# A change to a kernel

A Trainium2 kernel in raw Bass. Each change is traced through the code before it is run; then its result is given, and at the end why.

## The inputs

From the reference program:

~~~python
D_MODEL = 1024
BATCH = 1
SEQ = 512
DEPTH = 1
MLSTM_HEADS = 4
MLSTM_HEAD_DIM = D_MODEL // MLSTM_HEADS
MLSTM_WIDTH = MLSTM_HEADS * MLSTM_HEAD_DIM
MLSTM_CONV = 4
MLSTM_CHUNK = 128
ATTN_GROUPS = ((128, 1), (512, 4), (2048, 16))
ATTN_HEADS_PER_GROUP = 8
ATTN_HEAD_DIM = 64
ATTN_N_GROUPS = len(ATTN_GROUPS)
ATTN_HEADS = ATTN_N_GROUPS * ATTN_HEADS_PER_GROUP
ATTN_WIDTH = ATTN_HEADS * ATTN_HEAD_DIM
ATTN_OUT = ATTN_HEADS_PER_GROUP * ATTN_HEAD_DIM
ATTN_BLOCK = 128
N_BUCKETS = 32
MAX_DISTANCE = 2048
D_FF = -(-8 * D_MODEL // (3 * 256)) * 256
EPS = 1e-6
IN_SIZES = (MLSTM_WIDTH, MLSTM_WIDTH, MLSTM_WIDTH, 2 * MLSTM_HEADS, MLSTM_WIDTH,
            ATTN_WIDTH, ATTN_WIDTH, ATTN_WIDTH, 2 * D_MODEL)
IN_WIDTH = sum(IN_SIZES)
GLA_HEADS = 4
GLA_DK = 128
GLA_DV = 256
GLA_GATE_RANK = 16
GLA_TAU = 16.0
GLA_CHUNK = 64
NSA_HEADS = 8
NSA_GROUPS = 2
NSA_REP = NSA_HEADS // NSA_GROUPS
NSA_DH = 64
NSA_CMP_LEN = 32
NSA_CMP_STRIDE = 16
NSA_SLC_LEN = 64
def setup_inputs(seed=0):
    out = dict(first_inputs(seed))
    for name, value in second_inputs(seed + 1).items():
        if name != "x":
            out[name + "_2"] = value
    return out
def setup_inputs(seed=0):
    import zlib
    import numpy as np
    out = dict(_drawn_inputs(seed))
    spreads = {}
    factors = {'conv_b': 5.586, 'mlstm_norm_g': 4.632, 'nsa_cmp_pe_k_2': 29.98, 'norm_ffn_g': 3.435}
    for name, (base, spread) in spreads.items():
        noise = np.random.default_rng([zlib.crc32(name.encode()), seed]).standard_normal(out[name].shape)
        drawn = base * np.exp(spread * noise) if base else spread * noise
        out[name] = jnp.asarray(drawn.astype(out[name].dtype))
    for name, factor in factors.items():
        out[name] = (out[name] * factor).astype(out[name].dtype)
    return out
~~~

## The kernel

This version passes the check below. Parts that the changes do not touch are left out, as marked.

~~~python
import itertools
import numpy as np
import concourse.bass as bass
from concourse import mybir
from contextlib import ExitStack
D = 1024
S = 512
DFF = 2816
# ... lines 9 to 15 stand in the diff
FORM = (0, 2, 4, 6, 5, 3, 1)
LO_ON_POOL = ()
WARM_START = 9
EPS = 1e-6
# ... lines 20 to 35 left out
NCON = _at
# ... lines 37 to 42 left out
def unit_order():
    u = []
    def add(name, j, k0=0, k=8):
        u.append((name, j, k0, k))
# ... lines 47 to 53 stand in the diff
                if sfx not in PAIRED or t < PAIR_FROM:
                    add("gate" + sfx, t)
                    add("up" + sfx, t)
                elif t % 2 == 0:
                    for n in ("gate", "up"):
                        add(n + sfx, t)
                        add(n + sfx, t + 1)
                        for x in itertools.islice(behind, 1):
                            down(*x)
            for x in behind:
# ... lines 64 to 74 stand in the diff
            own = [own[x] for x in (0, 1, 4, 2, 3, 5)]
        for i, (n, j) in enumerate(own):
# ... lines 77 to 119 left out
UNITS = unit_order()
# ... lines 121 to 130 left out
def unit_of(name, j=0, k0=0):
    return AT[(name, j, k0)]
def turned_in(name):
    return 2 if name == "gk" else 1
def pair_start(i):
    name, j = UNITS[i][:2]
    if name[-1] == "2":
        return i - j % 2 if name in ("gate2", "up2") and "2" in PAIRED and j >= PAIR_FROM else None
    return i - j % 2 if name in ("gate", "up") and "" in PAIRED and j >= PAIR_FROM else None
def place_weights():
# ... lines 141 to 146 stand in the diff
        elif p == i:
            chunks = [((i, c), (h + c,), ("prod", i, c)) for c in range(7)]
        else:
            continue
        for key, at, reader in chunks:
# ... lines 152 to 158 left out
def place_raw():
    order, user, slot, before = list(range(NR)), {}, {}, {}
    for i, (name, j, k0, nk) in enumerate(UNITS):
# ... lines 162 to 175 left out
    def next(self, *name):
        self.n += self.by
        self.named(*name)
        return self.sem, self.by
    def named(self, *name):
        assert self.reached.setdefault(name, (self.sem, self.n)) == (self.sem, self.n), name
# ... lines 182 to 184 left out
    def wait_ge(self, sem, value):
        if sem is not None and self.passed.get(id(sem), 0) < value:
            self.passed[id(sem)] = value
            self.eng.wait_ge(sem, value)
# ... lines 189 to 191 left out
class Order:
    def __init__(self):
        self.ring, self.taken, self.turn = [0, 1, 2, 3], 0, 0
        self.holder, self.bank, self.before, self.later = {}, {}, {}, []
        self.turns_apart, self.fresh, self.steps = False, None, []
    def hold(self, bank, *key):
        self.bank[key], self.before[key] = bank, self.holder.get(bank)
        self.holder[bank] = key
    def sum_bank(self, *key):
        self.hold(self.ring[self.taken % len(self.ring)], *key)
        self.taken += 1
    def turn_bank(self, *key):
        self.hold(6 + self.turn % 2, *key)
        self.turn += 1
    def none(self, *a):
# ... lines 207 to 216 left out
    nsa_exp = few_exp = attention_exp = rest_yb = none
    few_scores = few_softmax = few_scale = few_turn = few_out = keep_yn = split_yn = rest_yn = none
    post_factor = post_norm = post_next = post_add = post_sum = behind_root = finish = none
# ... lines 220 to 226 stand in the diff
        self.total, self.q, self.acc, self.done = 4 * sum(isinstance(x, int) for x in self.work), 0, 0, 0
# ... lines 228 to 252 left out
    def drain(self, last=False):
# ... lines 254 to 323 left out
    if UNITS[i][0] in PARTS or UNITS[i][:1] + UNITS[i][2:3] == ("down", 16):
# ... lines 325 to 337 left out
def lead(e, a, norm, last=True):
# ... lines 339 to 413 left out
    for norm in ("n3", "n4"):
# ... lines 415 to 498 left out
    at = 9
# ... lines 500 to 542 left out
    at, e.turns_apart = unit_of("qa", 1), True
# ... lines 544 to 613 left out
def ffn(e, sfx, norm):
    e.enter_ffn(sfx)
    at = unit_of("gate" + sfx)
# ... lines 617 to 619 left out
    else:
        lead_post(e, at)
# ... lines 622 to 628 stand in the diff
    steps = []
    for i in range(at, end):
        nk, p = UNITS[i][3], pair_start(i)
        if p == i:
            steps += [("pair", i, c) for c in range(7)]
        elif p is None and nk == 6:
            steps.append(("unit", i, range(6)))
        elif p is None:
# ... lines 637 to 651 stand in the diff
    for n, (kind, i, x) in enumerate(steps):
        if kind == "pair":
# ... lines 654 to 672 left out
        while n_hi < len(chunks) and all(done[y] < n for y in W_BEFORE[chunks[n_hi]]):
            while n_add < min(n_hi + 2, len(chunks)):
                e.chunk_add(*chunks[n_add])
                n_add += 1
# ... lines 677 to 682 stand in the diff
        if kind == "unit":
# ... lines 684 to 700 left out
        e.chunk_lo(*y)
# ... lines 702 to 734 stand in the diff
    lead(e, at, "n3")
# ... lines 736 to 771 left out
    last = GLA_UNITS[3][2]
# ... lines 773 to 803 left out
    at = unit_of("mg")
# ... lines 805 to 905 left out
def build(nc, xT_d, wst_d, con_d, col_d, relb_d, oh_d, wa2_d, w1_d, w2_d, out_d, scr_d, mx_d):
# ... lines 907 to 911 left out
    AX = mybir.AxisListType.X
    with ExitStack() as ctx:
# ... lines 914 to 919 stand in the diff
        AL = sb("AL", [128, 8, 512], r32)
        RAW = sb("RAW", [128, NR, 1024])
        WH = sb("WH", [128, NW, 1024], r32)
        WL = sb("WL", [128, NW, 1024], r32)
# ... lines 924 to 927 left out
        PS = ctx.enter_context(nc.psum_tensor("PS", [128, 8, 512], f32))
        RB = sb("RB", [128, 512])[:, :]
        VT = sb("VT", [128, 512])
        GT = sb("GT", [128, 96])
        RC = sb("RC", [128, 16])
        reached = {}
        signals = []
        def signal(name, by=1):
            s = Signal(ctx.enter_context(nc.semaphore(name)), reached, by)
            signals.append(s)
            return s
        def at(*name):
            return reached[name] if counted else reached.get(name, (None, 0))
        counted = False
        unit_sum = signal("unit_sum")
        tokens_turned = signal("tokens_turned")
# ... lines 944 to 946 left out
        bank_read = signal("bank_read")
        pe_done = {n: signal("pe_" + n) for n in ("norm", "mlstm", "attn", "gla", "nsa")}
        act_done = {n: signal("act_" + n) for n in ("norm", "mlstm", "attn", "ffn", "gla", "nsa")}
        dve_done = {n: signal("dve_" + n) for n in ("norm", "mlstm", "attn", "ffn", "gla", "nsa")}
        pool_done = {n: signal("pool_" + n) for n in ("norm", "mlstm", "ffn", "gla")}
        raw_in = [signal(f"raw_in{i}", 16) for i in range(NR)]
        x_in = [signal(f"x_in{i}", 16) for i in range(5)]
        con_in, con_rest_in, col_in, table_in, vector_out = (
            signal(n, 16) for n in ("con_in", "con_rest_in", "col_in", "table_in", "vector_out"))
        max_out, max_in = signal("max_out", 16), [signal(f"max_in{h}", 16) for h in range(4)]
# ... lines 957 to 962 stand in the diff
        def col(name, j=0, p0=0, p1=128, n=1):
            return COL[p0:p1, COLS[name] + j:COLS[name] + j + n]
        def con(name, a=0, b=None, p0=0, p1=128):
            n = {"ident": 128, "big": 128, "mean": 1, "ba": 512, "bc": 124, "m01": 124, "glam": 128,
                 "unfold": 128, "strip": 4, "residue": 4}[name]
            return C[p0:p1, CON[name] + a:CON[name] + (n if b is None else b)]
        def ident(n=128):
            return con("ident", 0, n, 0, n)
# ... lines 971 to 973 left out
        def parts(a, *sizes):
            out = []
            for n in sizes:
                out.append(part(a, n))
                a += n
# ... lines 979 to 984 stand in the diff
            dims = [list(ap.ap[0])] + ([list(outer)] if outer else []) + [[-1, n]]
            return bass.AP(ap.tensor, ap.offset + start, dims)
        def wide(x, n):
            return bass.AP(x.tensor, x.offset, [list(x.ap[0]), [1, x.shape[1]], [0, n]])
        def spread_column(x, n=128):
            return bass.AP(x.tensor, x.offset, [list(x.ap[0]), [0, n]])
# ... lines 991 to 1006 left out
        ST = [stats[:, 48 * i:48 * i + 48].rearrange("p (x k b i) -> p x k b i", x=3, k=2, b=4) for i in range(2)]
# ... lines 1008 to 1041 left out
        OT2 = part(0, 4096).rearrange("p (j t) -> p j t", j=8)
        F2 = parts(0 if "2" in PAIRED else 5632, *[512] * 6)
        TF = part(18432, 1792)
        TH = {sfx: rounded(a, 7168) for sfx, a in (("", 0), ("2", 4096))}
        TL = {sfx: rounded(a, 7168) for sfx, a in (("", 7168), ("2", 11264))}
        def weight(X, i, k):
# ... lines 1048 to 1054 stand in the diff
        def raw(i):
            return RAW[:, R_SLOT[i], :]
# ... lines 1057 to 1062 left out
        def f_tiles(i):
            name, j = UNITS[i][:2]
            a = j // 8 * 8
            on_h = (name[-1] == "2") == (a == 8)
# ... lines 1067 to 1077 stand in the diff
        def moving(name, k0):
            if name in ("qm", "km", "vm", "if", "om", "qa", "ka", "va", "ga", "gb"):
# ... lines 1080 to 1095 left out
        def gate_tile(i):
            name, j, k0, nk = UNITS[i]
# ... lines 1098 to 1103 left out
            return ap.rearrange("p (r u) -> p u r", r=4)
        def by_time(ap):
# ... lines 1106 to 1115 stand in the diff
            if name == "n5":
                return SN3[:, 0, :]
            a, b, acc = SUMS[name]
            return acc if n == 0 else (a, b)[n % 2]
        def two_sums(norm):
            return (0, 7) if norm in ("n1", "post2") else (0,)
        def unit_tokens(i):
            name, j, k0, nk = UNITS[i]
# ... lines 1124 to 1134 left out
        class Sync(Order):
# ... lines 1136 to 1148 left out
            def load(s, i):
                name, j, k0, nk = UNITS[i]
# ... lines 1151 to 1158 left out
            def load_max(s, hs):
                sp.wait_ge(*at("max_out"))
                for h in hs:
# ... lines 1162 to 1166 left out
                    S.dma_start(MX[h], row).then_inc(*max_in[h].next("max", h))
            def enter_attention(s):
                sp.wait_ge(*at("vectors"))
                sp.wait_ge(*at("summed", 3, 3))
            def load_bias(s, hp):
                if hp > 1:
                    sp.wait_ge(*at("free", "qk", hp - 2, 3, 0))
                for i in (0, 1):
                    for g, a, n in ((2, 0, 128), (1, 128, 128), (0, 256, 256)):
                        src = bass.AP(scr_d.tensor, scr_d.offset + (g * 32 + 2 * hp + i) * 384, [[1, 128], [1, n]])
                        d = S.dma_start(BI[hp % 2][:, 512 * i + a:512 * i + a + n], src)
                        d.then_inc(*bias_in[hp % 2].next("bias", hp, i, g))
# ... lines 1179 to 1181 left out
            def enter_gla(s):
                sp.wait_ge(*at("free", "sum", unit_of("down", 0, 16)))
                for g in LS_ROWS[:3]:
                    S.dma_start(wa2[g:g + 16, :], wa2_d).then_inc(*wa2_in.next("wa2", g))
                S.dma_start(w2s, w2_d).then_inc(*w2_in.next("w2"))
            def compress_load(s):
# ... lines 1188 to 1201 stand in the diff
                for n in range(WARM_START):
                    T.matmul(PS[:, 7, 0:256], VT[:, 0:128], VT[:, 0:256], start=True, stop=True)
            def keep_warm(s, n):
                pe.wait_ge(*at("free", *s.holder[4]))
                for _ in range(n):
                    T.matmul(PS[:, 4, 0:256], ident(), con("ba", 0, 256), start=True, stop=True)
            def free(s, *key):
                if s.before[key]:
                    pe.wait_ge(*at("free", *s.before[key]))
            def products(s, i, ks):
                name, j, k0, nk = UNITS[i]
                XH, XL, x = moving(name, k0)
                out = PS[:, s.bank["sum", i], :]
                for k in ks:
                    wh, wl = weight(WH, i, k), weight(WL, i, k)
                    if k == 0:
                        s.free("sum", i)
                        pe.wait_ge(*at("lo", i))
                    pe.wait_ge(*at(x, "lo", k))
# ... lines 1221 to 1225 left out
            def hi_products(s, i, k):
                name, j, k0, nk = UNITS[i]
# ... lines 1228 to 1235 left out
            def lo_products(s, i, k):
                name, j, k0, nk = UNITS[i]
# ... lines 1238 to 1240 left out
            def pair_products(s, sfx, i, c):
# ... lines 1242 to 1250 left out
                for m in range(4):
# ... lines 1252 to 1254 left out
                    xh, xl = TH[sfx][:, x:x + 256], TL[sfx][:, x:x + 256]
# ... lines 1256 to 1259 left out
            def fold(s, norm):
# ... lines 1261 to 1269 left out
                t.then_inc(*pe_done["norm"].next("folded", norm))
            def mean(s, norm):
                b, ns = s.bank["mean", norm], two_sums(norm)
                s.free("mean", norm)
                pe.wait_ge(*at("con"))
                for n in ns:
                    pe.wait_ge(*(at("sq", norm, 7) if n else at("acc", norm, 6 if len(ns) > 1 else 7)))
                    t = T.matmul(PS[:, b, :], spread_column(con("mean", 0, 1)), sums(norm, n), start=n == 0,
                                 stop=n == ns[-1])
                t.then_inc(*pe_done["norm"].next("mean", norm))
            def spread(s, norm, what="spread", c=0, root=None):
                b = s.bank[what, norm]
                s.free(what, norm)
                pe.wait_ge(*at("con"))
                pe.wait_ge(*at(*(root or ("root", norm))))
                for q in range(4):
                    t = T.matmul(PS[:, b, q * 128:(q + 1) * 128], spread_column(RC[:, c + q:c + q + 1]), ident(),
                                 start=True, stop=True)
# ... lines 1288 to 1330 stand in the diff
                    return
# ... lines 1332 to 1337 left out
                else:
                    src, dst = unit_tokens(i)
                    pe.wait_ge(*(at("kd", UNITS[i][1]) if name == "gk" else at("free", "sum", i)))
                    for q in range(4):
                        t = T.transpose(PS[:, b, q * 128:(q + 1) * 128], src[:, q * 128:(q + 1) * 128], ident())
                t.then_inc(*tokens_turned.next("turned", i))
            def bias_vector(s, g):
# ... lines 1345 to 1349 left out
                t.then_inc(*pe_done["mlstm"].next("vector_sum", g))
# ... lines 1351 to 1582 left out
        class Scalar(Order):
# ... lines 1584 to 1605 left out
            def split(s, i):
                n = UNITS[i][3] * 128
                act.wait_ge(*at("raw", i))
                for key in W_BEFORE[i, None]:
                    act.wait_ge(*at(*key))
                t = A.activation(whole(WH, i, n), raw(i)[:, 0:n], ACT.Copy, scale=1.0)
                t.then_inc(*weight_hi.next("hi", i))
# ... lines 1613 to 1862 left out
            def split_yn(s, j):
                act.wait_ge(*at("free", "npv", j))
                act.wait_ge(*at("unit", unit_of("pg", 7)))
                t = A.activation(HH[:, j, :], NQ[j], ACT.Copy, scale=1.0)
                t.then_inc(*act_done["nsa"].next("yn", "hi", j))
            def post_next(s, name, j):
                if name == "post2":
                    act.wait_ge(*at("x", name, j))
# ... lines 1871 to 1887 stand in the diff
                V.memset(VT[:, :], 0.0).then_inc(*dve_done["norm"].next("warm_tile"))
                dve.wait_ge(*at("col"))
                V.tensor_tensor(GG, COL[:, COLS["final_g"]:COLS["final_g"] + 8], GG, ALU.mult).then_inc(
                    *dve_done["norm"].next("gg"))
                for j in range(8):
# ... lines 1893 to 1896 left out
                    elif j % 2:
                        for n in (j - 2, j - 1):
                            dve.wait_ge(*at("sq", "n1", n))
                            if n > 1:
                                dve.wait_ge(*at("acc", "n1", n - 1))
                            t = V.tensor_tensor(sums("n1", 0), sums("n1", 0), sums("n1", n), ALU.add)
                            t.then_inc(*dve_done["norm"].next("acc", "n1", n))
                V.memset(xc[:, 0:4], 0.0).then_inc(*dve_done["mlstm"].next("conv_start"))
            def scaled_lo(s, x, XH, XL, j, src, g):
# ... lines 1906 to 1908 left out
                t.then_inc(*dve_done["norm"].next(x, "lo", j))
# ... lines 1910 to 1913 left out
            def split(s, i):
                n = UNITS[i][3] * 128
                if lo_on_pool(i):
                    return
                dve.wait_ge(*at("raw", i))
                dve.wait_ge(*at("hi", i))
                t = V.tensor_tensor(whole(WL, i, n), raw(i)[:, 0:n], f(whole(WH, i, n)), ALU.subtract)
                t.then_inc(*weight_lo.next("lo", i))
# ... lines 1922 to 1990 left out
                    t = V.tensor_tensor(KEPT[:, 256:512], PS[:, s.bank["sum", i + 1], 256:512], HELD, ALU.add)
# ... lines 1992 to 2015 left out
                t = V.tensor_scalar(R1, PS[:, s.bank["mean", "n3"], :], EPS, None, ALU.add, ALU.bypass)
# ... lines 2017 to 2021 left out
                t = V.scalar_tensor_tensor(out=RB, in0=R1, scalar=EPS, in1=PS[:, s.bank["mean", "n4"], :], op0=ALU.mult,
                                           op1=ALU.add)
# ... lines 2024 to 2545 left out
            def post_norm(s, name, j):
# ... lines 2547 to 2551 left out
                t.then_inc(*dve_done["norm"].next("post", name, j))
                if j == 7:
                    dve_done["norm"].named("free", "factor", name)
            def post_next(s, name, j):
# ... lines 2556 to 2591 stand in the diff
                    V.tensor_tensor(XT[:, j, :], XT[:, j, :], TMP[name][j % 4], ALU.add).then_inc(
                        *dve_done["norm"].next("x", name, j))
        class Pool(Order):
            def start(s):
                G.memset(r3, 1.0).then_inc(*pool_done["mlstm"].next("gate_one"))
            def add_up(s, norm, n):
                if n in two_sums(norm):
                    return
                acc = sums(norm, 0)
                pool.wait_ge(*at("sq", norm, n))
                if n > 1:
                    pool.wait_ge(*at("acc", norm, n - 1))
                t = G.tensor_tensor(acc, acc, sums(norm, n), ALU.add)
                t.then_inc(*pool_done["norm"].next("acc", norm, n))
            def split(s, i):
                n = UNITS[i][3] * 128
                if not lo_on_pool(i):
                    return
                pool.wait_ge(*at("raw", i))
                pool.wait_ge(*at("hi", i))
                t = G.tensor_tensor(whole(WL, i, n), raw(i)[:, 0:n], f(whole(WH, i, n)), ALU.subtract)
                t.then_inc(*weight_lo_pool.next("lo", i))
# ... lines 2614 to 2627 left out
            def after(s, i, p):
                name, j, k0, nk = UNITS[i]
# ... lines 2630 to 2632 left out
            def fold(s, norm):
                pool.wait_ge(*at("free", "fold", norm))
                t = G.tensor_tensor(RC[:, 0:4], RC[:, 0:4], col("nhalf", 0, n=4), ALU.pow)
                t.then_inc(*pool_done["norm"].next("root", norm))
            def evict(s, i):
                name, j, k0, nk = UNITS[i]
                if name in ("out", "out2"):
                    s.add_up({"out": "n2", "out2": "post2"}[name], j)
                elif name in ("gate", "gate2"):
# ... lines 2642 to 2644 left out
                    t.then_inc(*pool_done["ffn"].next("silu2", i))
                elif name == "gk":
# ... lines 2647 to 2649 left out
                    G.tensor_tensor(kd, kx, EKD[j % 2], ALU.mult).then_inc(*pool_done["gla"].next("kd", j))
            def rms(s, dst, src, scale, done, *name):
                G.tensor_scalar(dst, src, scale, EPS, ALU.mult, ALU.add).then_inc(*done.next(*name, "mean"))
                pool.wait_ge(*at(*name, "mean"))
                G.tensor_tensor(dst, dst, col("nhalf", 0, n=dst.shape[1]), ALU.pow).then_inc(*done.next(*name))
            def numerators(s, h):
                pool.wait_ge(*at("aggr", h))
                s.rms(rs_m, var, 1.0, pool_done["mlstm"], "rs_m", h)
# ... lines 2658 to 2682 stand in the diff
                    G.tensor_tensor(XT[:, j, :], XT[:, j, :], TMP[name][j % 4], ALU.add).then_inc(
                        *pool_done["norm"].next("x", name, j))
        sp = pe = act = dve = pool = Waits(Mute())
        for engine in (Sync, Tensor, Scalar, Vector, Pool):
# ... lines 2687 to 2690 left out
        V, A, T, G, S = nc.vector, nc.scalar, nc.tensor, nc.gpsimd, nc.sync
        sp, act, pool, dve, pe = Waits(S), Waits(A), Waits(G), Waits(V), Waits(T)
# ... lines 2693 to 2708 left out
def constant_tables():
    con = np.zeros((128, NCON), np.float32)
# ... lines 2711 to 2716 left out
    end = 16 * np.arange(31) + 31
# ... lines 2718 to 2727 left out
    for g, (win, dil, step) in enumerate(((128, 1, 1), (512, 4, 4), (2048, 16, 4))):
        for i in range(384):
# ... lines 2730 to 2735 left out
            else:
                bkt = min(31, 16 + int(np.float32(np.log(np.float32(d) / np.float32(16)) / np.float32(np.log(128.0))
# ... lines 2738 to 2747 stand in the diff
    names = ["qm", "km", "vm", "if_", "om", "qa", "ka", "va", "ga", "gb"]
# ... lines 2749 to 2763 left out
    m.update({"pa": inputs["w_proj_a"][0], "pb": inputs["w_proj_b"][0], "out": inputs["w_out"][0],
              "gate": inputs["w_gate"][0], "up": inputs["w_up"][0], "down": inputs["w_down"][0],
              "pg": inputs["w_proj_gla_2"][0],
# ... lines 2767 to 2773 stand in the diff
            continue
        blk = m[name][k0 * 128:(k0 + nk) * 128, j * 128:(j + 1) * 128]
# ... lines 2776 to 2806 left out
def kernel(**inputs):
    import concourse.bacc as bacc
    from concourse.bass_utils import run_bass_kernel_spmd
    inputs = {k: np.asarray(v) for k, v in inputs.items()}
    con, oh = constant_tables()
# ... lines 2812 to 2827 left out
    arrays["w1"] = np.ascontiguousarray(w1.transpose(0, 2, 3, 1, 4)).reshape(2, 128, 1024)
    nc = bacc.Bacc("TRN2", target_bir_lowering=False, num_devices=1)
# ... lines 2830 to 2839 stand in the diff
~~~

## The check

Each version is built for the chip and then run in the instruction-level simulator with its race detector on. The run must end, and the outputs must be finite and agree with the reference within bounds. A version can fail by a data race, a semaphore race, a deadlock, NaN or inf, wrong values, a read of memory that it has not written, or a refusal by the build. The simulator fills memory that was never written with NaN and refuses most reads of bytes that still belong to an earlier tile.

## Change 1, to the kernel above

~~~diff
--- before.py
+++ after.py
@@ -9,7 +9,8 @@
 NR = 3
 NW = 3
 FFN_PARTS = [(0, 8), (8, 16), (16, 22)]
-LAST_K = (20, 8)
+LAST_K = 16
+LAST_S = 384
 PAIRED = ("", "2")
 PAIR_FROM = 8
 CHUNKS = ("a11", "a12", "s1", "a22", "s2", "s4", "s3")
@@ -47,7 +48,7 @@
     def ffn(sfx):
         def down(a, b, js):
             for j in js:
-                add("down" + sfx, j, a, (b - a) if b < 22 or not sfx else LAST_K[0] - a)
+                add("down" + sfx, j, a, b - a)
         behind = iter(())
         for a, b in FFN_PARTS:
             for t in range(a, b):
@@ -64,11 +65,11 @@
                 down(*x)
             if sfx in PAIRED and b < 22:
                 behind = iter([(a, b, (j,)) for j in range(8)])
-            else:
+            elif not sfx:
                 down(a, b, range(8))
         if sfx:
-            for x in range(2):
-                add("last2", x, *LAST_K)
+            for x in range(6):
+                add("last2", x, LAST_K)
     def head(h, between):
         own = [("qm", 0), ("qm", 1), ("km", 0), ("km", 1), ("vm", 0), ("vm", 1)]
         if h == 0:
@@ -141,6 +142,9 @@
     slot, before, holder, h = {}, {}, [None] * (2 * NW), 0
     for i in range(len(UNITS)):
         p = pair_start(i)
+        if UNITS[i][0] == "last2" and UNITS[i][1] < 4:
+            before[i, None] = [("prod", unit_of("up2", 20), 6)]
+            continue
         if p is None:
             h += h % 2
             chunks = [((i, None), (h, h + 1), ("unit", i))]
@@ -220,7 +224,8 @@
     keep_warm = none
     pair_products = pair_keep = pair_held = pair_add = pair_silu = pair_hi = pair_lo = none
     chunk_add = chunk_hi = chunk_lo = forms_x = forms = forms_hi = forms_lo = none
-    last_products = last_evict = last_fold = last_factor = last_norm = last_add = last_out = none
+    enter_last = last_products = last_evict = last_fold = last_factor = last_norm = last_add = last_out = none
+    x_tokens = o_tokens = tok_products = tok_square = tok_gain = tok_root = tok_final = tok_out = none
 class Fill:
     def __init__(self, e, work, points):
         self.e, self.work, self.points = e, list(work), points
@@ -622,7 +627,7 @@
         at += 4
     if sfx in PAIRED:
         return ffn_pairs(e, sfx, at)
-    end = unit_of("down" + sfx, 7, 16) + 1
+    end = unit_of("down", 7, 16) + 1
     for i in range(at, end):
         unit(e, i)
 def pair_steps(at, end):
@@ -637,15 +642,15 @@
             steps += [("unit", i, range(nk // 2)), ("unit", i, range(nk // 2, nk))]
     return steps
 def ffn_pairs(e, sfx, at):
-    end = unit_of("down" + sfx, 7, 16) + 1
+    end = unit_of("down2", 7, 8) + 1 if sfx else unit_of("down", 7, 16) + 1
     steps = pair_steps(at, end)
     done = {("unit", i): -1 for i in range(at)}
     for n, (kind, i, x) in enumerate(steps):
         done[("prod", i, x) if kind == "pair" else ("unit", i)] = n
-    beyond = min(end + 2, len(UNITS))
+    beyond = len(UNITS) if sfx else end + 2
     chunks = [(i, c) for i in range(at + 2, beyond) for c in ([None] if pair_start(i) is None else
                                                               range(7) if pair_start(i) == i else [])]
-    for i in range(at + 5, min(end + 5, len(UNITS))):
+    for i in range(at + 5, len(UNITS) if sfx else end + 5):
         e.load(i)
     forms = [(f, m) for m in range(4) for f in (e.forms_x, e.forms, e.forms_hi, e.forms_lo, e.none)]
     n_hi, n_add, pending, queue = 0, 0, [], []
@@ -677,6 +682,8 @@
             e.chunk_hi(*chunks[n_hi])
             pending.append(chunks[n_hi])
             n_hi += 1
+            if chunks[n_hi - 1][0] >= end:
+                break
         if n > 1 and forms:
             f, m = forms.pop(0)
             f(sfx, m)
@@ -702,33 +709,46 @@
     for y in chunks[n_hi:]:
         e.chunk_hi(*y)
         e.chunk_lo(*y)
-def last_norm(e, h, js):
-    for j in js:
-        e.last_norm(h, j)
-        e.last_add(h, j)
-        if j % 2:
-            e.last_out(h, j // 2)
 def last(e):
-    for h in (0, 1):
-        for p in range(4):
-            e.sum_bank("last", h, p)
-            e.last_products(h, p)
-            e.last_evict(h, p)
-            if (h, p) == (1, 1):
-                e.turn_bank("last_fold", 0)
-                e.last_fold(0, (2, 3))
-            if (h, p) == (1, 2):
-                e.turn_bank("last_factor", 0)
-                e.last_factor(0)
-                last_norm(e, 0, (0, 1, 2))
-    e.turn_bank("last_fold", 1)
-    last_norm(e, 0, (3, 4))
-    e.last_fold(1, (1, 2, 3))
-    last_norm(e, 0, (5, 6, 7))
-    e.keep_warm(4)
-    e.turn_bank("last_factor", 1)
-    e.last_factor(1)
-    last_norm(e, 1, range(8))
+    e.enter_last()
+    for j in range(8):
+        e.sum_bank("last", j)
+        e.last_products(j, range(6))
+        e.last_evict(j)
+    for d in (0, 1):
+        e.turn_bank("x_tok", d)
+        e.x_tokens(d)
+    for d in (0, 1):
+        e.sum_bank("tok", d)
+        e.o_tokens(d)
+    e.tok_products(0, range(1))
+    e.turn_bank("last_fold")
+    e.last_fold()
+    e.tok_products(0, range(1, 3))
+    e.turn_bank("last_factor")
+    e.last_factor()
+    for j in range(4):
+        e.last_norm(j)
+        e.last_add(j)
+    e.tok_products(0, range(3, 6))
+    e.tok_square(0)
+    e.last_out(0)
+    e.last_out(1)
+    for j in range(4, 7):
+        e.last_norm(j)
+        e.last_add(j)
+    e.tok_gain(0)
+    e.last_norm(7)
+    e.last_add(7)
+    e.last_out(2)
+    e.last_out(3)
+    e.tok_products(1, range(6))
+    e.tok_square(1)
+    e.tok_gain(1)
+    e.tok_root()
+    for d in (0, 1):
+        e.tok_final(d)
+        e.tok_out(d)
 def gla(e):
     e.enter_gla()
     at = unit_of("small2")
@@ -914,6 +934,7 @@
         def sb(name, shape, dt=f32):
             return ctx.enter_context(nc.sbuf_tensor(name, shape, dt))
         XT = sb("XT", [128, 8, 512])
+        H_at = -(-nc.sbuf_base // 32) * 32
         HH = sb("HH", [128, 8, 512], r32)
         HL = sb("HL", [128, 8, 512], r32)
         AH = sb("AH", [128, 8, 512], r32)
@@ -957,6 +978,7 @@
         bias_in = [signal(f"bias_in{i}", 16) for i in range(2)]
         wa2_in, w1_in, w2_in = signal("wa2_in", 16), signal("w1_in", 16), signal("w2_in", 16)
         out_done = [signal(f"out_done{i}", 16) for i in range(2)]
+        gain_in = signal("gain_in", 16)
         V = A = T = G = S = Mute()
         def f(ap):
             return ap.bitcast(f32)
@@ -979,6 +1001,9 @@
             return out
         def rounded(a, n):
             return nc.alloc_sbuf_tensor_at(f"AR{a}", [128, n], r32, offset=AR_at + 4 * a)[:, :]
+        def plain(which, j, n=512):
+            at_ = H_at + 2048 * (8 * "HH HL AH AL".split().index(which) + j)
+            return nc.alloc_sbuf_tensor_at(f"{which}plain{j}", [128, n], f32, offset=at_)[:, :]
         def heads_of(ap, t=4):
             return ap.rearrange("p (t e) -> p t e", t=t)
         def backwards(ap, start, n, outer=None):
@@ -1048,7 +1073,13 @@
             o = W_SLOT[i, None] * 512 + k * 128
             return X[:, o // 1024, o % 1024:o % 1024 + 128]
         def whole(X, i, n):
+            name, j = UNITS[i][:2]
+            if name == "last2" and j < 4:
+                return (TH if X is WH else TL)["2"][:, 1024 * j:1024 * j + n]
             return X[:, W_SLOT[i, None] // 2, 0:n]
+        def last_weight(X, k, o, n):
+            return whole(X, unit_of("last2", 3 * (o // 512) + k // 2, LAST_K), 1024)[:, k % 2 * 512 + o % 512:
+                                                                                     k % 2 * 512 + o % 512 + n]
         def chunk(X, i, c):
             h = W_SLOT[i, c]
             return X[:, h // 2, h % 2 * 512:h % 2 * 512 + 512]
@@ -1067,11 +1098,14 @@
             return f"f2{a}" if name[-1] == "2" else f"f{a}", HH if on_h else AH, HL if on_h else AL, j - a
         SUMS = {"n1": parts(13836, *[512] * 8), "n2": [SS0[:, 0:512], SS0[:, 512:1024], SS1[:, 0:512]],
                 "n3": parts(0, 512, 512, 512), "n4": parts(1536, 512, 512, 512), "post2": parts(0, 512, 512, 512),
-                "last0": parts(9728, 512, 512, 512), "last1": parts(11264, 512, 512, 512)}
+                "last": [plain("HH", n, LAST_S) for n in range(4)]}
         TMP = {"post2": parts(nsa_at + 8192, 512, 512, 512, 512)}
         SRC = {"post2": NM3}
         ON_DVE = {"post2": (0, 1)}
-        LT = parts(8704, 256, 256, 256, 256)
+        LT = [plain("HL", n, LAST_S) for n in range(4)]
+        OG, SQT = [plain("HL", 4 + d) for d in (0, 1)], plain("HL", 6)
+        XTK, GB = [plain("AL", 6 + d) for d in (0, 1)], [plain("AH", 6 + d) for d in (0, 1)]
+        TS = GT[:, 0:8]
         R1 = VT[:, :]
         SGT = VT[:, :]
         GG = COL[:, COLS["pre2"]:COLS["pre2"] + 8]
@@ -1106,10 +1140,8 @@
             return ap.rearrange("p (u r) -> p u r", r=4)
         def score_column(b):
             return 0 if b else 128
-        def half_of(X, h, p):
-            return X[:, 2 * p:2 * p + 2, 256 * h:256 * h + 256]
-        def pair_of(ap):
-            return ap.rearrange("p (j t) -> p j t", j=2)
+        def last_square(j):
+            return SUMS["last"][3 if j == 7 else 1 + j % 2 if j else 0]
         def sums(name, n):
             if name == "n1":
                 return SUMS[name][n]
@@ -1188,14 +1220,22 @@
                 sp.wait_ge(*at("across", 3, 1))
                 for c in (0, 1):
                     S.dma_start(W1[c], w1_d[c]).then_inc(*w1_in.next("w1", c))
-            def last_out(s, h, p):
-                if p % 2 == 0:
-                    sp.wait_ge(*at("x", "last", h, 2 * p))
-                    sp.wait_ge(*at("x", "last", h, 2 * p + 1))
-                    S.dma_start(half_of(out_d, h, p), half_of(XT, h, p)).then_inc(*out_done[0].next("out", h, p))
+            def enter_last(s):
+                sp.wait_ge(*at("unit", unit_of("down2", 7, 0)))
+                for d in (0, 1):
+                    S.dma_start(GB[d], wst_d[len(UNITS), :, 512 * d:512 * d + 512]).then_inc(*gain_in.next("gain", d))
+            def last_out(s, p):
+                sp.wait_ge(*at("x", "last", 2 * p))
+                sp.wait_ge(*at("x", "last", 2 * p + 1))
+                o = out_d[:, 2 * LAST_S * p:2 * LAST_S * (p + 1)].rearrange("p (j t) -> p j t", j=2)
+                S.dma_start(o, XT[:, 2 * p:2 * p + 2, 0:LAST_S]).then_inc(*out_done[0].next("out", p))
+            def tok_out(s, d):
+                if d == 0:
+                    sp.wait_ge(*at("tok_final", d))
+                    S.dma_start(out_d[:, 3072:3584], OG[d]).then_inc(*out_done[0].next("out", "tok", d))
             def finish(s):
-                sp.wait_ge(*at("out", 1, 2))
-                sp.wait_ge(*at("out", 1, 3))
+                sp.wait_ge(*at("out", "tok", 0))
+                sp.wait_ge(*at("out", "tok", 1))
         class Tensor(Order):
             def start(s):
                 pe.wait_ge(*at("warm_tile"))
@@ -1288,43 +1328,58 @@
                 t.then_inc(*pe_done["norm"].next(what, norm))
             def post_factor(s, name):
                 s.spread(name, "factor")
-            def last_products(s, h, p):
-                b = s.bank["last", h, p]
-                i = unit_of("last2", p // 2, LAST_K[0])
-                s.free("last", h, p)
-                pe.wait_ge(*at("lo", i))
+            def last_products(s, j, ks):
+                out = PS[:, s.bank["last", j], 0:LAST_S]
+                s.free("last", j)
+                for k in ks:
+                    pe.wait_ge(*at("lo", unit_of("last2", 3 * (j // 4) + k // 2, LAST_K)))
+                    pe.wait_ge(*at("f216", "lo", k))
+                    wh, wl = last_weight(WH, k, 128 * j, 128), last_weight(WL, k, 128 * j, 128)
+                    T.matmul(out, wh, AH[:, k, 0:LAST_S], start=k == 0, stop=False)
+                    T.matmul(out, wh, AL[:, k, 0:LAST_S], start=False, stop=False)
+                    m = T.matmul(out, wl, AH[:, k, 0:LAST_S], start=False, stop=k == 5)
+                m.then_inc(*unit_sum.next("last", j))
+            def x_tokens(s, d):
+                b = s.bank["x_tok", d]
+                s.free("x_tok", d)
                 for n in range(4):
-                    x, k = n // 2, n % 2
-                    o, w = x * 256, (4 * (p % 2) + n) * 128
-                    out, hs = PS[:, b, o:o + 256], slice(256 * h, 256 * h + 256)
-                    wh, wl = weight(WH, i, w // 128), weight(WL, i, w // 128)
-                    pe.wait_ge(*at("f216", "lo", 4 + k))
-                    T.matmul(out, wh, AH[:, 4 + k, hs], start=n == 0, stop=False)
-                    T.matmul(out, wh, AL[:, 4 + k, hs], start=False, stop=False)
-                    m = T.matmul(out, wl, AH[:, 4 + k, hs], start=False, stop=n == 3)
-                m.then_inc(*unit_sum.next("last", h, p))
-            def last_fold(s, h, ps):
-                b, norm = s.bank["last_fold", h], f"last{h}"
-                s.free("last_fold", h)
-                pe.wait_ge(*at("con"))
-                for p in ps:
-                    pe.wait_ge(*at("acc" if p == ps[0] else "sq", norm, p))
-                    src = sums(norm, 0 if p == ps[0] else p)
-                    for x in range(2):
-                        for q in range(2):
-                            o = 256 * x + 128 * q
-                            t = T.matmul(PS[:, b, q:q + 1], src[:, o:o + 128], con("mean", 0, 1),
-                                         start=p == ps[0] and x + q == 0, stop=p == 3 and x + q == 2)
-                t.then_inc(*pe_done["norm"].next("folded", norm))
-            def last_factor(s, h):
-                b = s.bank["last_factor", h]
-                s.free("last_factor", h)
-                pe.wait_ge(*at("root", f"last{h}"))
-                for q in range(2):
-                    c = 2 * h + q
-                    t = T.matmul(PS[:, b, q * 128:(q + 1) * 128], spread_column(RC[:, c:c + 1]), ident(), start=True,
+                    t = T.transpose(PS[:, b, 128 * n:128 * n + 128], XT[:, 4 * d + n, LAST_S:512], ident())
+                t.then_inc(*tokens_turned.next("x_tok", d))
+            def o_tokens(s, d):
+                b = s.bank["tok", d]
+                s.free("tok", d)
+                for n in range(4):
+                    pe.wait_ge(*at("free", "sum", unit_of("down2", 4 * d + n, 8)))
+                    T.matmul(PS[:, b, 128 * n:128 * n + 128], OT2[:, 4 * d + n, LAST_S:512], ident(), start=n == 0,
+                             stop=False)
+            def tok_products(s, d, ks):
+                out = PS[:, s.bank["tok", d], :]
+                for k in ks:
+                    xh, xl = AH[:, k, LAST_S:512], AL[:, k, LAST_S:512]
+                    wh, wl = last_weight(WH, k, 512 * d, 512), last_weight(WL, k, 512 * d, 512)
+                    T.matmul(out, xh, wh, start=False, stop=False)
+                    T.matmul(out, xh, wl, start=False, stop=False)
+                    m = T.matmul(out, xl, wh, start=False, stop=k == 5)
+                    if k == 5:
+                        m.then_inc(*unit_sum.next("tok", d))
+            def last_fold(s):
+                b = s.bank["last_fold",]
+                s.free("last_fold")
+                for j in (6, 7):
+                    pe.wait_ge(*at("sq" if j == 7 else "acc", "last", j))
+                    src = last_square(j if j == 7 else 0)
+                    for q in range(3):
+                        t = T.matmul(PS[:, b, q:q + 1], src[:, 128 * q:128 * q + 128], con("mean", 0, 1),
+                                     start=j == 6 and q == 0, stop=j == 7 and q == 2)
+                t.then_inc(*pe_done["norm"].next("folded", "last"))
+            def last_factor(s):
+                b = s.bank["last_factor",]
+                s.free("last_factor")
+                pe.wait_ge(*at("root", "last"))
+                for q in range(3):
+                    t = T.matmul(PS[:, b, q * 128:(q + 1) * 128], spread_column(RC[:, q:q + 1]), ident(), start=True,
                                  stop=True)
-                t.then_inc(*pe_done["norm"].next("last_factor", h))
+                t.then_inc(*pe_done["norm"].next("last_factor"))
             def after(s, i, p):
                 name = UNITS[i][0]
                 if name not in TOKENS or p != turned_in(name):
@@ -1871,17 +1926,41 @@
                     s.scaled_hi("h4", HH, j, XT[:, j, :], col("fpre2", j))
                     t = A.activation(SN3[:, j, :], XT[:, j, :], ACT.Square, scale=1.0)
                     t.then_inc(*act_done["norm"].next("sq", "n5", j))
-            def last_evict(s, h, p):
-                act.wait_ge(*at("free", "last", h, p))
-                if p == 3:
-                    act.wait_ge(*at("acc", f"last{h}", 1))
-                t = A.activation(pair_of(sums(f"last{h}", p)), half_of(OT2, h, p), ACT.Square)
-                t.then_inc(*act_done["norm"].next("sq", f"last{h}", p))
-            def last_out(s, h, p):
-                if p % 2:
-                    act.wait_ge(*at("x", "last", h, 2 * p))
-                    act.wait_ge(*at("x", "last", h, 2 * p + 1))
-                    A.dma_start(half_of(out_d, h, p), half_of(XT, h, p)).then_inc(*out_done[1].next("out", h, p))
+            def enter_last(s):
+                A.activation(RC[:, 14:15], RC[:, 12:13], ACT.Ln, bias=col("eps"))
+            def last_evict(s, j):
+                act.wait_ge(*at("free", "last", j))
+                if 2 < j < 7:
+                    act.wait_ge(*at("acc", "last", j - 2))
+                t = A.activation(last_square(j), OT2[:, j, 0:LAST_S], ACT.Square)
+                t.then_inc(*act_done["norm"].next("sq", "last", j))
+            def x_tokens(s, d):
+                act.wait_ge(*at("x_tok", d))
+                t = A.activation(XTK[d], PS[:, s.bank["x_tok", d], :], ACT.Copy, scale=1.0)
+                t.then_inc(*act_done["norm"].next("free", "x_tok", d))
+            def last_fold(s):
+                act.wait_ge(*at("folded", "last"))
+                t = A.activation(RC[:, 4:7], PS[:, s.bank["last_fold",], 0:3], ACT.Ln, bias=col("eps"))
+                t.then_inc(*act_done["norm"].next("ln", "last"))
+                act.wait_ge(*at("ln", "last"))
+                t = A.activation(RC[:, 0:3], RC[:, 4:7], ACT.Exp, scale=-0.5)
+                t.then_inc(*act_done["norm"].next("root", "last"))
+            def tok_square(s, d):
+                act.wait_ge(*at("tok", d))
+                t = A.activation(SQT, PS[:, s.bank["tok", d], :], ACT.Square, accum_out=TS[:, d:d + 1])
+                t.then_inc(*act_done["norm"].next("sq", "tok", d))
+            def tok_root(s):
+                act.wait_ge(*at("sq", "tok", 1))
+                act.wait_ge(*at("tok_bias"))
+                t = A.activation(TS[:, 3:4], TS[:, 1:2], ACT.Ln, bias=TS[:, 2:3], scale=1.0 / D)
+                t.then_inc(*act_done["norm"].next("ln", "tok"))
+                act.wait_ge(*at("ln", "tok"))
+                t = A.activation(TS[:, 4:5], TS[:, 3:4], ACT.Exp, scale=-0.5)
+                t.then_inc(*act_done["norm"].next("root", "tok"))
+            def tok_out(s, d):
+                if d == 1:
+                    act.wait_ge(*at("tok_final", d))
+                    A.dma_start(out_d[:, 3584:4096], OG[d]).then_inc(*out_done[1].next("out", "tok", d))
         class Vector(Order):
             def start(s):
                 V.memset(RC[:, 12:13], 0.0).then_inc(*dve_done["norm"].next("awake"))
@@ -2556,36 +2635,42 @@
                 if name == "post2":
                     dve.wait_ge(*at("x", name, j))
                     s.scaled_lo("h4", HH, HL, j, XT[:, j, :], col("fpre2", j))
-            def last_evict(s, h, p):
-                dve.wait_ge(*at("last", h, p))
-                for j in (2 * p, 2 * p + 1):
-                    dve.wait_ge(*at("free", "sum", unit_of("down2", j, 16)))
-                x = half_of(OT2, h, p)
-                t = V.tensor_tensor(x, x, pair_of(PS[:, s.bank["last", h, p], :]), ALU.add)
-                t.then_inc(*bank_read.next("free", "last", h, p))
-            def last_fold(s, h, ps):
-                c = 2 * h
-                dve.wait_ge(*at("folded", f"last{h}"))
-                t = V.tensor_scalar(RC[:, c:c + 2], PS[:, s.bank["last_fold", h], 0:2], EPS, None, ALU.add, ALU.bypass)
-                t.then_inc(*dve_done["norm"].next("free", "last_fold", h))
-            def last_norm(s, h, j):
-                hs = slice(256 * h, 256 * h + 256)
-                dve.wait_ge(*at("last_factor", h))
-                dve.wait_ge(*at("free", "last", h, j // 2))
-                if 8 * h + j > 3:
-                    g, i = divmod(8 * h + j - 4, 8)
-                    dve.wait_ge(*at("x", "last", g, i))
-                t = V.scalar_tensor_tensor(out=LT[j % 4], in0=OT2[:, j, hs], scalar=col("fpost2", j),
-                                           in1=PS[:, s.bank["last_factor", h], 0:256], op0=ALU.mult, op1=ALU.mult)
-                t.then_inc(*dve_done["norm"].next("post", "last", h, j))
-                if j == 7:
-                    dve_done["norm"].named("free", "last_factor", h)
-            def last_add(s, h, j):
+            def last_evict(s, j):
+                dve.wait_ge(*at("last", j))
+                dve.wait_ge(*at("free", "sum", unit_of("down2", j, 8)))
+                x = OT2[:, j, 0:LAST_S]
+                t = V.tensor_tensor(x, x, PS[:, s.bank["last", j], 0:LAST_S], ALU.add)
+                t.then_inc(*bank_read.next("free", "last", j))
+            def last_norm(s, j):
+                dve.wait_ge(*at("last_factor"))
+                dve.wait_ge(*at("free", "last", j))
+                if j > 3:
+                    dve.wait_ge(*at("x", "last", j - 4))
+                t = V.scalar_tensor_tensor(out=LT[j % 4], in0=OT2[:, j, 0:LAST_S], scalar=col("fpost2", j),
+                                           in1=PS[:, s.bank["last_factor",], 0:LAST_S], op0=ALU.mult, op1=ALU.mult)
+                t.then_inc(*dve_done["norm"].next("post", "last", j))
+            def last_add(s, j):
                 if j in (3, 5, 7):
-                    x = XT[:, j, 256 * h:256 * h + 256]
-                    dve.wait_ge(*at("post", "last", h, j))
+                    x = XT[:, j, 0:LAST_S]
+                    dve.wait_ge(*at("post", "last", j))
                     t = V.tensor_tensor(x, x, LT[j % 4], ALU.add)
-                    t.then_inc(*dve_done["norm"].next("x", "last", h, j))
+                    t.then_inc(*dve_done["norm"].next("x", "last", j))
+            def tok_gain(s, d):
+                dve.wait_ge(*at("tok", d))
+                dve.wait_ge(*at("gain", 1))
+                t = V.tensor_tensor(OG[d], PS[:, s.bank["tok", d], :], GB[d], ALU.mult)
+                t.then_inc(*dve_done["norm"].next("tok_gain", d))
+                if d == 0:
+                    dve.wait_ge(*at("sq", "tok", 0))
+                    t = V.tensor_scalar(TS[:, 2:3], TS[:, 0:1], 1.0 / D, EPS, ALU.mult, ALU.add)
+                    t.then_inc(*dve_done["norm"].next("tok_bias"))
+            def tok_final(s, d):
+                dve.wait_ge(*at("root", "tok"))
+                dve.wait_ge(*at("free", "x_tok", d))
+                dve.wait_ge(*at("tok_gain", d))
+                t = V.scalar_tensor_tensor(out=OG[d], in0=OG[d], scalar=TS[:, 4:5], in1=XTK[d], op0=ALU.mult,
+                                           op1=ALU.add)
+                t.then_inc(*dve_done["norm"].next("tok_final", d))
             def post_add(s, name, j):
                 if j in ON_DVE[name]:
                     dve.wait_ge(*at("post", name, j))
@@ -2658,25 +2743,19 @@
             def gla_outs(s, h):
                 pool.wait_ge(*at("squared", h))
                 s.rms(gst[:, 8:12], gst[:, 0:4], 1.0 / 256, pool_done["gla"], "rs_g", h)
-            def last_evict(s, h, p):
-                norm = f"last{h}"
-                if p in ((1, 2), (1,))[h]:
-                    pool.wait_ge(*at("sq", norm, p))
-                    if p == 2:
-                        pool.wait_ge(*at("acc", norm, 1))
-                    G.tensor_tensor(sums(norm, 0), sums(norm, 0), sums(norm, p), ALU.add).then_inc(
-                        *pool_done["norm"].next("acc", norm, p))
-            def last_fold(s, h, ps):
-                c = 2 * h
-                pool.wait_ge(*at("free", "last_fold", h))
-                t = G.tensor_tensor(RC[:, c:c + 2], RC[:, c:c + 2], col("nhalf", 0, n=2), ALU.pow)
-                t.then_inc(*pool_done["norm"].next("root", f"last{h}"))
-            def last_add(s, h, j):
+            def last_evict(s, j):
+                if 0 < j < 7:
+                    pool.wait_ge(*at("sq", "last", j))
+                    if j > 1:
+                        pool.wait_ge(*at("acc", "last", j - 1))
+                    acc = last_square(0)
+                    G.tensor_tensor(acc, acc, last_square(j), ALU.add).then_inc(*pool_done["norm"].next("acc", "last", j))
+            def last_add(s, j):
                 if j not in (3, 5, 7):
-                    x = XT[:, j, 256 * h:256 * h + 256]
-                    pool.wait_ge(*at("post", "last", h, j))
+                    x = XT[:, j, 0:LAST_S]
+                    pool.wait_ge(*at("post", "last", j))
                     t = G.tensor_tensor(x, x, LT[j % 4], ALU.add)
-                    t.then_inc(*pool_done["norm"].next("x", "last", h, j))
+                    t.then_inc(*pool_done["norm"].next("x", "last", j))
             def post_add(s, name, j):
                 if j not in ON_DVE[name]:
                     pool.wait_ge(*at("post", name, j))
@@ -2738,10 +2817,10 @@
                                                   * np.float32(16))))
             oh[bkt, g, i] = 1.0
     return con, oh.reshape(33, 1152)
-def pack_last(w, j):
-    k0 = LAST_K[0]
-    blk = w[k0 * 128:(k0 + 2) * 128, j * 512:j * 512 + 512].reshape(2, 128, 4, 128)
-    return blk.transpose(1, 2, 0, 3).reshape(128, 1024)
+def pack_last(w, x):
+    k, d = LAST_K + x % 3 * 2, x // 3
+    blk = w[k * 128:(k + 2) * 128, d * 512:d * 512 + 512].reshape(2, 128, 512)
+    return blk.transpose(1, 0, 2).reshape(128, 1024)
 def pack_units(inputs):
     w_in, w_in2 = inputs["w_in"][0], inputs["w_in_2"][0]
     pts = np.cumsum([0, 1024, 1024, 1024, 8, 1024, 1536, 1536, 1536, 1024, 1024])
@@ -2767,7 +2846,8 @@
               "pn": inputs["w_proj_nsa_2"][0].reshape(2, 4, 64, 1024).transpose(1, 0, 2, 3).reshape(512, 1024), "out2": inputs["w_out_2"][0],
               "gate2": inputs["w_ffn_gate_2"][0], "up2": inputs["w_ffn_up_2"][0], "down2": inputs["w_ffn_down_2"][0]})
     order = unit_order()
-    w = np.zeros((len(order), 128, 1024), np.float32)
+    w = np.zeros((len(order) + 1, 128, 1024), np.float32)
+    w[len(order)] = inputs["norm_ffn_post_2"][0][None, :]
     for i, (name, j, k0, nk) in enumerate(order):
         if name == "last2":
             w[i] = pack_last(m["down2"], j)
@@ -2830,10 +2910,12 @@
     f32 = mybir.dt.float32
     aps = [nc.dram_tensor(n, arrays[n].shape, f32, kind="ExternalInput").ap()
            for n in ("xT", "wst", "con", "col", "relb", "oh", "wa2", "w1", "w2")]
-    out = nc.dram_tensor("out", (128, 8, 512), f32, kind="ExternalOutput").ap()
+    out = nc.dram_tensor("out", (128, 4096), f32, kind="ExternalOutput").ap()
     scr = nc.dram_tensor("scr", (3, 24, 384), f32, kind="Internal").ap()
     mx = nc.dram_tensor("mx", (4, 512), f32, kind="Internal").ap()
     build(nc, *aps, out, scr, mx)
     r = run_bass_kernel_spmd(nc, [arrays], core_ids=[0])
     y = r.results[0]["out"]
-    return np.ascontiguousarray(y.transpose(1, 0, 2).reshape(1024, 512).T)[None]
+    n = 8 * LAST_S
+    first = y[:, 0:n].reshape(128, 8, LAST_S).transpose(2, 1, 0).reshape(LAST_S, D)
+    return np.ascontiguousarray(np.concatenate([first, y[:, n:4096]]))[None]
~~~

### Trace

1. Hunks in order.
- Constants: `LAST_K = 16`, `LAST_S = 384`.
- `unit_order`: down2 parts at k0 = 0 and 8 only, then six `last2` units.
- `place_weights`: `last2` 0-3 get no slot in WH/WL.
- `ffn_pairs`: new end, chunk and load ranges, and a break.
- `last`: rewritten, with PSUM sum banks for `last` j and `tok` d, and turn banks for `x_tok`, `last_fold` and `last_factor`.
- Buffers: `H_at` and `plain`, float32 views over HH, HL, AH and AL. `gain_in` is a new semaphore, and TS lies on GT.
- Engines: new or rewritten methods on all five.
- Host: packing, a gain row and the output layout.

2. Unit order. For part (16, 22), `behind` holds eight down2 units with k0 = 8. Even t = 16, 18, 20 release 2 each, six in all, and the remaining loop adds j = 6 and 7. `elif not sfx` suppresses down2 at 16, so `unit_of("down2", 7, 8) + 1` is the first last2. `add("last2", x, LAST_K)` takes k = 8, so n = 1024 and the key is ("last2", x, 16), the key that `last_weight` asks for.

3. Are the packed weights indexed as packed? Unit x holds k = 16 + 2(x%3) and features 512(x//3). For j = 0, k = 0: unit 0, columns 0-127. For j = 5, k = 3: o = 640, unit 3 + 1 = 4, columns 512 + 128 to 512 + 256. For tok d = 1, k = 5: unit 5, columns 512-1023. All match `transpose(1, 0, 2)`.

4. Do the four relocated units overwrite live data? TH["2"] starts at 4096 and TL["2"] at 11264. The units take 4096 elements of each 7168, and OT2 ends at 4096. The gate is `("prod", unit_of("up2", 20), 6)`: up2 20 begins the last pair and steps run c = 0..6, so this is the last reader of TH and TL. DVE's lo write waits on `at("hi", i)`, which follows that gate. Units 4 and 5 take the next of three whole slots, last used by down2 5 and 6 at k0 = 8. Those are in `done` before the end, and the trailing loop issues anything left.

5. Loads. All remaining `e.load(i)` precede `enter_last` on SP, and RAW recycling depends on the splits in `ffn_pairs`. Those wait on PE steps already issued, and none waits on the gain DMAs. No cycle appears in the printed lines. The lines that drain the f216 queue are left out.

6. Does `plain` hit the intended tensor? XT is allocated, then H_at is rounded to 32, then HH, HL, AH, AL follow at 16384 bytes each. The formula gives 2048·(8·index + j), which is one j row. The names used (HH 0-3, HL 0-6, AL 6-7, AH 6-7) never repeat.

7. Are those rows dead? `f_tiles` puts f28 on HH/HL, and f20 and f216 on AH/AL. f216 has six tiles, rows 0-5, so AH/AL 6-7 last held f20. GB waits for down2 7 at k0 = 0, the last f20 reader. HH and HL writes follow `last` products, issued after every k0 = 8 unit on PE, where matmuls complete in program order. XTK follows `x_tok`, later still.

8. Square buffers. j = 0 goes to row 0, j = 1, 3, 5 to row 2, j = 2, 4, 6 to row 1, j = 7 to row 3. j = 3 waits acc 1, and j = 6 waits acc 4. Pool adds 1..6. PE folds row 0 after acc 6 and row 3 after sq 7. The sum covers all eight, and Ln with eps and Exp(-0.5) give the root.

9. Bank holders. If the ring has four banks, `tok` 0 and 1 follow `last` 4 and 5, and each `s.free` waits for the DVE read. `last_fold` and `last_factor` follow x_tok 0 and 1, whose "free" names ACT signals. The ring's setting is left out.

10. `o_tokens` writes four disjoint column blocks with start only at n = 0. The other blocks find clear bits and overwrite, as the Trainium skill's PSUM page describes, and `tok_products` then accumulates over the full 512 with start False. No other start touches that bank meanwhile: fold and factor are on turn banks. OT2 is read after `free sum down2 j 8`, in columns 384-511, while DVE `last_evict` changes 0-383. No overlap.

11. Readers of the tok bank. ACT `tok_square` waits `at("tok", d)`, and DVE `tok_gain` waits `at("tok", d)` and `at("gain", 1)`. Are the two reads ordered? For d = 0 DVE first has `last_norm` 4-6, which only delays it. For d = 1 both may start at once. DVE waits for sq tok 0 only after its gain multiply, and never for sq tok 1. The PSUM page says two engines reading one bank and quadrant collide on the chip. Neither read changes bytes, so an ordinary access race does not arise; whether the detector reports read against read is not shown. This stays open.

12. Semaphores. gain 1 is value 32 on one semaphore carrying two DMAs, so both have landed and d = 0 is covered too. out_done[0] carries five DMAs, and `finish` waits for all 80. out_done[1] carries one, value 16. No partial count is relied on.

13. Token arithmetic. TS2 = TS0/D + EPS, then Ln(TS1/D + TS2) and Exp(-0.5). `tok_bias` waits for sq tok 0, and `tok_root` waits for both. `tok_final` waits root, XTK and tok_gain. SQT is written twice by ACT, in order, with no reader. OG is multiplied by the gain row, broadcast over partitions by the host.

14. Residual. `last_norm(j)` for j > 3 waits x j-4 before reusing LT. DVE adds 3, 5, 7 and Pool the rest. SP waits both tiles of a pair, then writes 768 columns per p, up to 3072. Tokens 384-511 go to 3072-4095, and the host's reshape matches. XT columns 384-511 are only read.

15. Names. Each new method is in the `none` lists. `col("eps")` needs an entry in a left-out table. RC[:, 12:13] is memset at the start.

16. Weighing. Addressing, lifetimes, counts and arithmetic close. The riskiest new access is the last2 weights in TH, closed by the `("prod", unit_of("up2", 20), 6)` gate. The one open place is the ACT and DVE read pair on the tok 1 bank, which would show as a bank conflict if reported. A pass is the likelier forecast.

Verdict before the run: it passes the check (chance of passing: 66 in 100).

### Result

The version failed with a data race.

~~~text
PsumBankConflict: PSUM bank conflict (core 0): DVE READ(PS) and the earlier Activation READ(PS) both use PSUM bank 4, partitions 0-31, and nothing orders them: the earlier instruction is Activation instruction #1101 and engine DVE is only synchronized with Activation instructions through #1100.
Prior Instruction I-3240 : ACT Activation wait:S[unit_sum]>=461 out=[dt.float32@HLplain6_73_set:[[512, 128], [1, 512]], dt.float32@GT_set:[[96, 128], [1, 1]]] in=[dt.float32@PS_set+2048:[[4096, 128], [1, 512]], 0, 1, 0] func=ActivationFunctionType.Square  update:S[act_norm]++1
Current Instruction I-7680 : DVE TensorTensor wait:S[gain_in]>=32 out=[dt.float32@HLplain4_71_set:[[512, 128], [1, 512]]] in=[dt.float32@PS_set+2048:[[4096, 128], [1, 512]], dt.float32@AHplain6_76_set:[[512, 128], [1, 512]]] op=AluOpType.mult  update:S[dve_norm]++1
~~~

## Trying a fix

Step 11 found this pair. The message shows it at `tok` 0: Activation #1101, the Square in `tok_square`, and the DVE multiply into HLplain4, `OG[0]`, both read bank 4 unordered. `tok_gain` must wait for the Square of its own d, which covers `tok` 1 too.

~~~diff
--- before.py
+++ after.py
@@ -2658,4 +2658,5 @@
             def tok_gain(s, d):
                 dve.wait_ge(*at("tok", d))
+                dve.wait_ge(*at("sq", "tok", d))
                 dve.wait_ge(*at("gain", 1))
                 t = V.tensor_tensor(OG[d], PS[:, s.bank["tok", d], :], GB[d], ALU.mult)
~~~

Each Square increments `act_norm` on completion, and DVE now waits for that count before its multiply reads the same bank, for d = 0 and d = 1. No cycle arises: `tok_square` waits only for PE, and `tok_root`, which needs `tok_bias`, is issued after both Squares. No count or space changes. The remaining risk is a fault hidden behind the stop, in the final token steps or the values, so a pass is likely but not certain. Chance of passing: 85 in 100.

The patched version failed with a data race.

~~~text
RaceCondition: Single-core race (core 0)
WRITE(HLplain6_73) without proper synchronization with prior op WRITE(HLplain6_73) which is Activation instruction #1101, but this WRITE is only synchronized with Activation instructions through #1100.
Prior Instruction I-3240 : ACT Activation wait:S[unit_sum]>=461 out=[dt.float32@HLplain6_73_set:[[512, 128], [1, 512]], dt.float32@GT_set:[[96, 128], [1, 1]]] in=[dt.float32@PS_set+2048:[[4096, 128], [1, 512]], 0, 1, 0] func=ActivationFunctionType.Square  update:S[act_norm]++1
Current Instruction I-3242 : ACT Activation wait:S[unit_sum]>=462 out=[dt.float32@HLplain6_73_set:[[512, 128], [1, 512]], dt.float32@GT_set+1:[[96, 128], [1, 1]]] in=[dt.float32@PS_set+2560:[[4096, 128], [1, 512]], 0, 1, 0] func=ActivationFunctionType.Square  update:S[act_norm]++1
~~~

### A second try, on top of the first

The first fault is gone: the bank 4 conflict is no longer reported, and another that it hid now shows. Both instructions named are Activation's Squares in `tok_square`: #1101, I-3240, reads `tok` 0, and I-3242 reads bank 5, PS_set+2560, for `tok` 1. Both write all 512 columns of `SQT`, HLplain6. The second waits only for `unit_sum` 462, a count from PE, so Activation is synchronized with itself only through #1100. Steps 11 and 13 of the trace took queue order as enough, at most for step 13's `SQT`. The fault lies in the new `tok_square`, which reuses one buffer with no wait. With one `SQT` shared, a repair has to order the second write after the completion of the first. A wait on `at("sq", "tok", 0)` for d = 1 does so without another buffer. The square rows, `LT` and `OG` already have such waits.

~~~diff
--- before.py
+++ after.py
@@ -1948,4 +1948,6 @@
             def tok_square(s, d):
                 act.wait_ge(*at("tok", d))
+                if d:
+                    act.wait_ge(*at("sq", "tok", 0))
                 t = A.activation(SQT, PS[:, s.bank["tok", d], :], ACT.Square, accum_out=TS[:, d:d + 1])
                 t.then_inc(*act_done["norm"].next("sq", "tok", d))
~~~

The second Square now starts only after the first has incremented `act_norm`, so both writes of `SQT` are ordered. The first Square needs nothing from the second, so no cycle forms, and no count changes. The later steps, `tok_root`, `tok_final` and the two output DMAs, each wait for their producers in the printed lines. What remains is a hidden fault in those last steps or in the values compared at the end, which weighs lightly against a pass. Chance of passing: 86 in 100.

The patched version passed the check.

The run confirms both waits together: no bank conflict or SQT race is reported, and the values agree. The patched version was not run on a chip. The first wait cures the bank conflict, because DVE's multiply now starts only after the Square of the same d has completed. The second wait orders the two Squares, as the detector asks. Nothing reads SQT, so that second wait protects no output. The later `dve.wait_ge(*at("sq", "tok", 0))` is now redundant. "Steps 11 and 13 of the trace took queue order as enough": only step 13 said "in order"; step 11 spoke of delay.

## Why change 1 failed

The PSUM page of the Trainium skill gives the first rule: two engines on one bank and quadrant at once collide, reads against reads included. It reports error 1004 and mostly wrong data when such reads overlap, so a run on the chip would go wrong whenever the two overlap in time; that overlap is not run here. A shared wait on the matmul orders neither reader after the other.

Before the change the printed `last` methods had no such pair. DVE alone read each `last` sum and the fold and factor banks, and ACT squared `OT2` in SBUF.

The second rule is the race detector's. For two writes of the same SBUF bytes by Activation, as here, it wants the second ordered after the completion of the first, by a direct wait, through a chain of waits or by an explicit drain; their order in the queue does not count. It is not a rule for every engine: the kernel that passed has TensorE write one PSUM bank repeatedly with no wait between, as in the `WARM_START` loop. The old `last_evict` kept it: with p = 3 it waited for `acc` 1, and so for the Square with p = 1 that had used the same row. `tok_square` reused `SQT` without a wait. A wait or a second buffer answers this rule, but a second buffer orders no PSUM read.

The trace in hindsight. Step 11 found the right place and the right rule, then let it go. It said of `d = 0` that DVE "first has `last_norm` 4-6, which only delays it", and confined the danger to `d = 1`. A delay is no order, and none of the printed waits ahead of the multiply names `sq tok 0`. The run failed on exactly that pair.

The step also said that two reads change no bytes and left the matter to an unknown detector. The check as printed lists a data race without naming PSUM bank conflicts, but the PSUM page includes reads against reads. An unordered pair that breaks that rule should have weighed against a pass. Step 16 repeated the error by leaving only tok 1 open.

Step 11 even recorded that DVE waits for sq tok 0 only after its gain multiply, but did not conclude that this wait came one instruction too late for the bank.

Step 13 saw the second fault as well: "SQT is written twice by ACT, in order, with no reader." The sentence is true and shows that no output depends on the order, but it is no reason for a pass. Step 8 had traced such a reuse through its waits for the square rows, and the same test on `SQT` finds none. The patched version orders both bank pairs and the two writes. What step 13 says of `tok_bias` is true, and the recount of step 12 holds.

To carry over. When a change lets two engines access one PSUM bank and quadrant, be it two reads or different columns, look for a wait, direct or through a chain, that puts the later access after the completion of the earlier one; a shared wait on the matmul and earlier work on the queue do not order two reads. Ask the same of a scratch buffer in SBUF that one engine writes twice, even if nothing reads it.
